# Rescheduling of the summed modulation chunks: per-chunk plan, sum delays, accumulator placement and their ordering waits

A Trainium2 kernel in raw Bass, reviewed for correctness before it was run.

## The reference

~~~python
import math
import jax, jax.numpy as jnp
from jax import lax
import numpy as np
D_MODEL = 1024
BATCH = 1
SEQ = 256
DEPTH = 2
GRID_W = 64
CTX_LEN = 256
EPS = 1e-6
N_BRANCH = 4
BRANCH_W = 512
POOL_GROUPS = 4
POOL_GC = BRANCH_W // POOL_GROUPS
POOL_WINDOWS = (2, 4, 8, 16)
DIFF_HEADS = 4
DIFF_DH = 64
DIFF_DV = BRANCH_W // DIFF_HEADS
DIFF_QBLOCK = 128
ROPE_BASE = 10000.0
SGU_GROUPS = 4
SGU_GC = BRANCH_W // SGU_GROUPS
SGU_CHUNK = 128
NA_HEADS = 8
NA_DH = BRANCH_W // NA_HEADS
NA_WIN_R = 8
NA_WIN_C = 16
N_EXPERTS = 16
EC_CAPACITY = 2
D_EXPERT = 1024
COL_SIZES = (
    DIFF_HEADS * 2 * DIFF_DH,
    BRANCH_W,
    BRANCH_W,
    BRANCH_W,
    DIFF_HEADS * 2 * DIFF_DH,
    BRANCH_W,
    BRANCH_W,
    BRANCH_W,
    BRANCH_W,
    N_BRANCH * D_MODEL,
)
KV_COLS = sum(COL_SIZES[:4])
IN_COLS = sum(COL_SIZES)
kernel_name = "hybrid_gated_branch_dit_block"
def rmsnorm(x, g):
    xf = x.astype(jnp.float32)
    y = xf * lax.rsqrt(jnp.mean(xf * xf, axis=-1, keepdims=True) + EPS)
    return y.astype(x.dtype) * g
def layernorm(x, g):
    xf = x.astype(jnp.float32)
    xc = xf - jnp.mean(xf, axis=-1, keepdims=True)
    y = xc * lax.rsqrt(jnp.mean(xc * xc, axis=-1, keepdims=True) + EPS)
    return y.astype(x.dtype) * g
def modulate(h, shift, scale):
    return h * (1 + scale) + shift
def split_cols(z, sizes):
    offs = np.cumsum(sizes)[:-1]
    return jnp.split(z, [int(o) for o in offs], axis=-1)
def rope_tables(T):
    t = jnp.arange(T)
    row = (t // GRID_W).astype(jnp.float32)
    col = (t % GRID_W).astype(jnp.float32)
    nf = DIFF_DH // 4
    inv = ROPE_BASE ** (-jnp.arange(nf, dtype=jnp.float32) / nf)
    ar = row[:, None] * inv
    ac = col[:, None] * inv
    return (jnp.cos(ar), jnp.sin(ar), jnp.cos(ac), jnp.sin(ac))
def rotate(x, cos, sin):
    x1, x2 = jnp.split(x, 2, axis=-1)
    return jnp.concatenate([x1 * cos - x2 * sin, x1 * sin + x2 * cos], axis=-1).astype(x.dtype)
def rope2d(x, tabs):
    cr, sr, cc, sc = [a[None, :, None, None, :] for a in tabs]
    xr, xcol = jnp.split(x, 2, axis=-1)
    return jnp.concatenate([rotate(xr, cr, sr), rotate(xcol, cc, sc)], axis=-1)
def pool_mixer(z, w_pool, scale):
    B, T, _ = z.shape
    zf = z.reshape(B, T, POOL_GROUPS, POOL_GC).astype(jnp.float32)
    cs = jnp.concatenate([jnp.zeros((B, 1, POOL_GROUPS, POOL_GC), jnp.float32),
                          jnp.cumsum(zf, axis=1)], axis=1)
    t = jnp.arange(T)
    means = []
    for g, w in enumerate(POOL_WINDOWS):
        lo = jnp.clip(t - w // 2, 0, T)
        hi = jnp.clip(t + w // 2, 0, T)
        cnt = (hi - lo).astype(jnp.float32)[None, :, None]
        means.append((cs[:, hi, g] - cs[:, lo, g]) / cnt)
    pooled = jnp.stack(means, axis=2)
    d = (pooled - zf).astype(z.dtype)
    y = jnp.einsum('btgc,gce->btge', d, w_pool)
    return y.reshape(B, T, BRANCH_W) * scale
def compute_lambda(lam_p, lam_init):
    lp = lam_p.astype(jnp.float32)
    return jnp.exp(jnp.sum(lp[0] * lp[1])) - jnp.exp(jnp.sum(lp[2] * lp[3])) + lam_init
def diff_attend(q, k, v, lam, lam_init, g):
    s = jnp.einsum('bqhmd,bkhmd->bhmqk', q, k).astype(jnp.float32) * (DIFF_DH ** -0.5)
    p = jax.nn.softmax(s, axis=-1)
    a = (p[:, :, 0] - lam * p[:, :, 1]).astype(v.dtype)
    o = jnp.einsum('bhqk,bkhe->bqhe', a, v)
    o = rmsnorm(o, g) * (1.0 - lam_init)
    return o.reshape(o.shape[0], o.shape[1], BRANCH_W)
def diff_latent(q, k, v, lam, lam_init, g):
    B, T = q.shape[0], q.shape[1]
    nb = T // DIFF_QBLOCK
    qb = jnp.moveaxis(q.reshape(B, nb, DIFF_QBLOCK, DIFF_HEADS, 2, DIFF_DH), 1, 0)
    ob = lax.map(lambda qi: diff_attend(qi, k, v, lam, lam_init, g), qb)
    return jnp.moveaxis(ob, 0, 1).reshape(B, T, BRANCH_W)
def dense_attend(q, k, v, heads, dh):
    B, Q, _ = q.shape
    K = k.shape[1]
    qh = q.reshape(B, Q, heads, dh)
    kh = k.reshape(B, K, heads, dh)
    vh = v.reshape(B, K, heads, dh)
    s = jnp.einsum('bqhd,bkhd->bhqk', qh, kh).astype(jnp.float32) * (dh ** -0.5)
    p = jax.nn.softmax(s, axis=-1).astype(v.dtype)
    return jnp.einsum('bhqk,bkhd->bqhd', p, vh).reshape(B, Q, heads * dh)
def na_latent(q, k, v, k_ctx, v_ctx, rpb):
    B, T, _ = q.shape
    rows = T // GRID_W
    kr = min(NA_WIN_R, rows)
    grid = lambda a: a.reshape(B, rows, GRID_W, NA_HEADS, NA_DH)
    qg, kg, vg = grid(q), grid(k), grid(v)
    kc = k_ctx.reshape(B, -1, NA_HEADS, NA_DH)
    vc = v_ctx.reshape(B, -1, NA_HEADS, NA_DH)
    cols = np.arange(GRID_W)
    col_start = np.clip(cols - NA_WIN_C // 2, 0, GRID_W - NA_WIN_C)
    col_idx = col_start[:, None] + np.arange(NA_WIN_C)[None, :]
    dc_idx = col_idx - cols[:, None] + (NA_WIN_C - 1)
    nloc = kr * NA_WIN_C
    scale = NA_DH ** -0.5
    def row_fn(args):
        r, q_row = args
        r0 = jnp.clip(r - kr // 2, 0, rows - kr)
        kwin = lax.dynamic_slice_in_dim(kg, r0, kr, axis=1)[:, :, col_idx]
        vwin = lax.dynamic_slice_in_dim(vg, r0, kr, axis=1)[:, :, col_idx]
        dr_idx = r0 + jnp.arange(kr) - r + (NA_WIN_R - 1)
        bias = rpb[:, dr_idx][:, :, dc_idx].transpose(0, 2, 1, 3)
        s_loc = jnp.einsum('bqhd,biqjhd->bhqij', q_row, kwin).astype(jnp.float32) * scale \
            + bias.astype(jnp.float32)[None]
        s_ctx = jnp.einsum('bqhd,bkhd->bhqk', q_row, kc).astype(jnp.float32) * scale
        s = jnp.concatenate([s_loc.reshape(B, NA_HEADS, GRID_W, nloc), s_ctx], axis=-1)
        p = jax.nn.softmax(s, axis=-1).astype(v.dtype)
        p_loc = p[..., :nloc].reshape(B, NA_HEADS, GRID_W, kr, NA_WIN_C)
        p_ctx = p[..., nloc:]
        return jnp.einsum('bhqij,biqjhd->bqhd', p_loc, vwin) + jnp.einsum('bhqk,bkhd->bqhd', p_ctx, vc)
    out = lax.map(row_fn, (jnp.arange(rows), jnp.moveaxis(qg, 1, 0)))
    return jnp.moveaxis(out, 0, 1).reshape(B, T, BRANCH_W)
def sgu_mixer(u, v, g, w_s, b):
    B, T, _ = u.shape
    n = T // SGU_CHUNK
    u = jax.nn.gelu(u)
    v = layernorm(jax.nn.gelu(v), g)
    vr = v.reshape(B, n, SGU_CHUNK, SGU_GROUPS, SGU_GC)
    f = jnp.einsum('gpq,bnqgc->bnpgc', w_s, vr) + b.T[None, None, :, :, None]
    return u * f.reshape(B, T, BRANCH_W)
def merge(branches, gates, w_br, w_out):
    B, T, _ = gates.shape
    br = jnp.stack(branches, axis=2)
    proj = jnp.einsum('btie,ied->btid', br, w_br)
    gsig = jax.nn.sigmoid(gates.reshape(B, T, N_BRANCH, D_MODEL))
    return jnp.sum(gsig * proj, axis=2) @ w_out
def token_mixer(hx, hc, tabs, p, lam, lam_init, with_ctx_out):
    B, T, _ = hx.shape
    w_in = p['w_in']
    dk, dv, nk, nv, dq, nq, pz, su, sv, gz = split_cols(hx @ w_in, COL_SIZES)
    dk_c, dv_c, nk_c, nv_c = split_cols(hc @ w_in[:, :KV_COLS], COL_SIZES[:4])
    dshape = lambda a: a.reshape(a.shape[0], a.shape[1], DIFF_HEADS, 2, DIFF_DH)
    vshape = lambda a: a.reshape(a.shape[0], a.shape[1], DIFF_HEADS, DIFF_DV)
    k_all = jnp.concatenate([dshape(dk_c), rope2d(dshape(dk), tabs)], axis=1)
    v_all = jnp.concatenate([vshape(dv_c), vshape(dv)], axis=1)
    diff_x = diff_latent(rope2d(dshape(dq), tabs), k_all, v_all, lam, lam_init, p['diff_subln_g'])
    na_x = na_latent(nq, nk, nv, nk_c, nv_c, p['na_rpb'])
    pool_x = pool_mixer(pz, p['pool_w'], p['pool_scale'])
    sgu_x = sgu_mixer(su, sv, p['sgu_norm_g'], p['sgu_w'], p['sgu_b'])
    out_x = merge([pool_x, diff_x, sgu_x, na_x], gz, p['w_br'], p['w_out'])
    if not with_ctx_out:
        return out_x, None
    dq_c, nq_c, pz_c, su_c, sv_c, gz_c = split_cols(hc @ w_in[:, KV_COLS:], COL_SIZES[4:])
    diff_c = diff_attend(dshape(dq_c), dshape(dk_c), vshape(dv_c), lam, lam_init, p['diff_subln_g'])
    na_c = dense_attend(nq_c, nk_c, nv_c, NA_HEADS, NA_DH)
    pool_c = pool_mixer(pz_c, p['pool_w'], p['pool_scale'])
    sgu_c = sgu_mixer(su_c, sv_c, p['sgu_norm_g'], p['sgu_w'], p['sgu_b'])
    out_c = merge([pool_c, diff_c, sgu_c, na_c], gz_c, p['w_br'], p['w_out'])
    return out_x, out_c
def ec_moe(h, router_w, w1, w3, w2):
    B, T, D = h.shape
    cap = EC_CAPACITY * T // N_EXPERTS
    aff = jax.nn.softmax((h @ router_w).astype(jnp.float32), axis=-1)
    gate, idx = lax.top_k(jnp.swapaxes(aff, 1, 2), cap)
    xs = jax.vmap(lambda hb, ib: hb[ib])(h, idx)
    hid = jax.nn.silu(jnp.einsum('becd,edf->becf', xs, w1)) * jnp.einsum('becd,edf->becf', xs, w3)
    y = jnp.einsum('becf,efd->becd', hid, w2) * gate[..., None].astype(h.dtype)
    return jax.vmap(lambda ib, yb: jnp.zeros((T, D), h.dtype).at[ib.reshape(-1)].add(yb.reshape(-1, D)))(idx, y)
def setup_inputs(seed: int = 0) -> dict:
    key = jax.random.key(seed)
    ks = jax.random.split(key, 24)
    nrm = lambda k, shape, s: jax.random.normal(k, shape, jnp.float32) * s
    D, L, E, F = D_MODEL, DEPTH, N_EXPERTS, D_EXPERT
    return {
        'x': nrm(ks[0], (BATCH, SEQ, D), 1.0),
        'c': nrm(ks[1], (BATCH, D), 1.0),
        'ctx': nrm(ks[2], (BATCH, CTX_LEN, D), 1.0),
        'c_ctx': nrm(ks[3], (D,), 1.0),
        'w_mod': nrm(ks[4], (L, D, 6 * D), 0.5 * D ** -0.5),
        'b_mod': nrm(ks[5], (L, 6 * D), 0.02),
        'norm1_g': 1.0 + nrm(ks[6], (L, D), 0.02),
        'norm2_g': 1.0 + nrm(ks[7], (L, D), 0.02),
        'w_in': nrm(ks[8], (L, D, IN_COLS), D ** -0.5),
        'pool_w': nrm(ks[9], (L, POOL_GROUPS, POOL_GC, POOL_GC), POOL_GC ** -0.5),
        'pool_scale': 1.0 + nrm(ks[10], (L, BRANCH_W), 0.1),
        'diff_lambda': nrm(ks[11], (L, 4, DIFF_DH), 0.1),
        'diff_subln_g': 1.0 + nrm(ks[12], (L, DIFF_DV), 0.02),
        'sgu_norm_g': 1.0 + nrm(ks[13], (L, BRANCH_W), 0.02),
        'sgu_w': nrm(ks[14], (L, SGU_GROUPS, SGU_CHUNK, SGU_CHUNK), SGU_CHUNK ** -0.5),
        'sgu_b': 1.0 + nrm(ks[15], (L, SGU_GROUPS, SGU_CHUNK), 0.1),
        'na_rpb': nrm(ks[16], (L, NA_HEADS, 2 * NA_WIN_R - 1, 2 * NA_WIN_C - 1), 0.1),
        'w_br': nrm(ks[17], (L, N_BRANCH, BRANCH_W, D), BRANCH_W ** -0.5),
        'w_out': nrm(ks[18], (L, D, D), D ** -0.5),
        'router_w': nrm(ks[19], (L, D, E), D ** -0.5),
        'moe_w1': nrm(ks[20], (L, E, D, F), D ** -0.5),
        'moe_w3': nrm(ks[21], (L, E, D, F), D ** -0.5),
        'moe_w2': nrm(ks[22], (L, E, F, D), F ** -0.5),
        'final_g': 1.0 + nrm(ks[23], (D,), 0.02),
    }
def reference(x, c, ctx, c_ctx, w_mod, b_mod, norm1_g, norm2_g, w_in, pool_w, pool_scale,
              diff_lambda, diff_subln_g, sgu_norm_g, sgu_w, sgu_b, na_rpb, w_br, w_out,
              router_w, moe_w1, moe_w3, moe_w2, final_g):
    T = x.shape[1]
    tabs = rope_tables(T)
    silu_c = jax.nn.silu(c)
    silu_cc = jax.nn.silu(c_ctx)
    x_lat, x_ctx = x, ctx
    for l in range(DEPTH):
        last = l == DEPTH - 1
        lam_init = 0.8 - 0.6 * math.exp(-0.3 * l)
        p = {'w_in': w_in[l], 'pool_w': pool_w[l], 'pool_scale': pool_scale[l],
             'diff_subln_g': diff_subln_g[l], 'sgu_norm_g': sgu_norm_g[l], 'sgu_w': sgu_w[l],
             'sgu_b': sgu_b[l], 'na_rpb': na_rpb[l], 'w_br': w_br[l], 'w_out': w_out[l]}
        lam = compute_lambda(diff_lambda[l], lam_init)
        sh1, sc1, g1, sh2, sc2, g2 = jnp.split(silu_c @ w_mod[l] + b_mod[l], 6, axis=-1)
        csh1, csc1, cg1, csh2, csc2, cg2 = jnp.split(silu_cc @ w_mod[l] + b_mod[l], 6, axis=-1)
        hx = modulate(rmsnorm(x_lat, norm1_g[l]), sh1[:, None], sc1[:, None])
        hc = modulate(rmsnorm(x_ctx, norm1_g[l]), csh1, csc1)
        mix_x, mix_c = token_mixer(hx, hc, tabs, p, lam, lam_init, not last)
        x_lat = x_lat + g1[:, None] * mix_x
        hx2 = modulate(rmsnorm(x_lat, norm2_g[l]), sh2[:, None], sc2[:, None])
        x_lat = x_lat + g2[:, None] * ec_moe(hx2, router_w[l], moe_w1[l], moe_w3[l], moe_w2[l])
        if not last:
            x_ctx = x_ctx + cg1 * mix_c
            hc2 = modulate(rmsnorm(x_ctx, norm2_g[l]), csh2, csc2)
            x_ctx = x_ctx + cg2 * ec_moe(hc2, router_w[l], moe_w1[l], moe_w3[l], moe_w2[l])
    return rmsnorm(x_lat, final_g)
_drawn_inputs = setup_inputs
def setup_inputs(seed=0):
    import zlib
    import numpy as np
    out = dict(_drawn_inputs(seed))
    spreads = {}
    factors = {'norm1_g': 5.33,
     'norm2_g': 5.848,
     'diff_lambda': 3.451,
     'diff_subln_g': 8.0,
     'sgu_norm_g': 8.0,
     'sgu_b': 3.22,
     'na_rpb': 8.0,
     'final_g': 2.908}
    for name, (base, spread) in spreads.items():
        noise = np.random.default_rng([zlib.crc32(name.encode()), seed]).standard_normal(out[name].shape)
        drawn = base * np.exp(spread * noise) if base else spread * noise
        out[name] = __import__('jax').numpy.asarray(drawn.astype(out[name].dtype))
    for name, factor in factors.items():
        out[name] = (out[name] * factor).astype(out[name].dtype)
    return out
~~~

## The kernel before

This version passed the check below.

Parts that the change does not touch are left out, as marked.

~~~python
import math
from contextlib import ExitStack
import numpy as np
import concourse.bass as bass
from concourse import mybir
D = 1024
T = 256
L = 2
GRID_W = 64
NBR = 4
E = 16
CAP = 2 * T // E
NA_C = 16
RPB_R, RPB_C = 15, 31
POOL_W = (2, 4, 8, 16)
EPS = 1e-6
KD = D // 128
MQ = 256
PQ = D // MQ
NEG = -1.0e30
NSLOT = 6
ESLOT = 6
EARLY_SLOTS = 3
EXTRA = (2, 3)
EARLY_LOADS = ((), ((6, 5), (17, 2), (21, 8), (26, 0)))
PIECES = 4
GROUPS = [("su", "f", 3584), ("sv", "t", 4096), ("pz", "f", 3072), ("dk", "f", 0), ("dv", "t", 512),
          ("nk", "f", 1024), ("nv", "t", 1536), ("dq", "f", 2048), ("nq", "f", 2560)]
KV = ("dk", "dv", "nk", "nv")
GATE_COL = 4608
AUX = ("rope", "f", "pool")
POOL_AFTER = (("dq", 2), ("dq", 3), ("nq", 0), ("nq", 1))
NW = 4 * len(GROUPS)
NC_ALL = NW + NBR * KD + KD
MERGE_ORDER = (0, 2, 1, 3)
KV_CHUNKS = 4 * (1 + max(i for i, g in enumerate(GROUPS) if g[0] in KV))
C_ID, C_SELC = 0, 128
C_FIRST = 136
C_PERM = 136
C_COS, C_SIN = 264, 520
C_TRI, C_ONE = 776, 904
C_IOTA, C_MASK = 1032, 1064
C_CNT = 1128
C_ALL = C_CNT + 4 * 16
P_POOLW, P_SGUW, P_RW, P_SGUB, P_LAM = 0, 512, 1024, 1152, 1664
P_PSC, P_SUBG, P_SGUG = 1920, 1924, 1925
P_ALL = 1929
S_N1, S_N2, S_C, S_B = 0, 16, 32, 48
S_ALL = S_B + 4 * KD * L
# ... lines 50 to 92 left out
def w_units(l):
    units, later, nw, na, nt = [], [], 0, 0, 0
    for i, (name, kind, col) in enumerate(GROUPS):
        wide = name in KV or streams(l) == 2
        tiles = 4 if wide else 2
        for ch in range(4):
# ... lines 99 to 103 left out
            else:
                units.append(dict(kind="part", name=name, ch=ch, q=q, banks=[(nw + m) % 4 for m in range(tiles)]))
                if ch == 3:
                    for m in range(tiles):
                        nt += m < tiles - 1
                        units.append(dict(kind="tile", name=name, m=m, q=q, bank=(nw + m) % 4, last=m == tiles - 1,
                                          sums=nt, by="act" if name == "sv" or m % 2 else "dve"))
                    nw += tiles
            for u in later:
# ... lines 113 to 116 left out
                later.append(dict(kind="rope", name=name, pair=ch // 2, by="dve"))
            if (name, ch) in POOL_AFTER:
                later.append(dict(kind="pool", name="pz", g=POOL_AFTER.index((name, ch)), by="act"))
            if name == "dk":
                later.append(dict(kind="f", name="su", g=ch, by="dve"))
    units += [dict(u, bank=4 + (na + n) % 3) for n, u in enumerate(later)]
    return by_engine(units)
def splits_here(u):
    return u["kind"] == "w" or (u["kind"] == "part" and u["ch"] < 3) or (u["kind"] == "tile" and u["last"])
def attention_blocks(l):
    return [(kind, s, qt, h) for kind in ("diff", "na") for s in range(streams(l)) for qt in range(2)
            for h in range(4)]
def attention_slots(l):
    return len(attention_blocks(l)) + 6
def tr_units(l):
    blocks = attention_blocks(l)
    nb = len(blocks)
    units = []
    for i in range(attention_slots(l)):
        if i >= 7 and (i - 7) % 4 == 0 and (i - 7) // 4 < nb // 8:
            units.append(dict(kind="o", g=(i - 7) // 4, by="act", slot=i))
        if 0 <= i - 1 < nb:
            units.append(dict(kind="p", b=i - 1, a=0, by="act", slot=i))
            if blocks[i - 1][0] == "na":
                units.append(dict(kind="p", b=i - 1, a=1, by="dve", slot=i))
    for t, u in enumerate(units):
        u["t"] = t
    return by_engine(units)
def summed_mods(l):
    return [(l, 3), (l, 4), (l, 2)] + ([(l + 1, 0), (l + 1, 1)] if l + 1 < L else [])
def late_mod(l):
    return [(l, 5)]
def chunk_plan(l):
    by_q, by_n = {}, {}
    if l == 0:
        for a in range(3):
            for k in range(KD):
                by_q[1 + 10 * a + k] = [(a, k)]
        todo = [(a, k) for a in (3, 4) for k in range(KD)]
        for n in range(NBR * KD // 2, NBR * KD):
            by_n[n] = [todo.pop(0) for _ in range(min(1 + n % 2, len(todo)))]
    else:
        todo = [(a, k) for a in range(3) for k in range(KD)]
        for q in range(KV_CHUNKS - 16, KV_CHUNKS):
            by_q[q] = [todo.pop(0) for _ in range(1 + q % 2)]
        assert not todo
    return by_q, by_n
def sum_plan(l):
    parts, plan = summed_mods(l), []
    for at_ in chunk_plan(l):
        sums, turns, cols = {}, {}, {}
        for u, chunks in at_.items():
            for a, k in chunks:
                if k == KD - 1:
                    sums[u + 2] = a
                    if parts[a][1] % 3 < 2:
                        turns[u + 4] = a
                    if parts[a][1] % 3 == 1:
                        cols[u + 5] = a
        plan.append((sums, turns, cols))
    return plan
def merge_steps(l):
    half, slots = NBR * KD // 2, attention_slots(l)
    steps = []
    for n in range(2 * half):
        u = dict(n=n, p=n // KD, v=n % KD, att=[])
        if n < half:
            u["att"] = list(range(n * slots // half, (n + 1) * slots // half))
        steps.append(u)
    return steps
def unit_events(u):
    events = [("gates", 0), ("gates", 1), ("proj", None)]
    n, k, order = len(u["att"]), len(events), []
    for i, e in enumerate(events):
        order.append(e)
        order += [("att", u["att"][j]) for j in range(n) if (j + 1) * k // n - 1 == i]
    return order
def paired(v, k):
    return v.rearrange("t (j p r) -> t j r p", p=128, r=4)[:, k // 4, k % 4, :]
def build(nc, A, out):
    f32, f32r = mybir.dt.float32, mybir.dt.float32r
    ACT = mybir.ActivationFunctionType
    ALU = mybir.AluOpType
    AX = mybir.AxisListType
    ds = bass.ds
    ctx = ExitStack()
    with ctx:
        def sb(name, shape, dt=f32, where=ctx):
            return where.enter_context(nc.sbuf_tensor(name, shape, dt))
        def signal(name, *per_layer):
            return Signal(ctx.enter_context(nc.semaphore(name)), list(per_layer))
        def counter(name):
            return ctx.enter_context(nc.semaphore(name))
        ring_par = sb("ring_par", [128, 8192])
# ... lines 211 to 217 left out
        x = x_work[:, 0:4 * D].rearrange("p (a b) -> p a b", a=4)
        work = x_work[:, 4 * D:].rearrange("p (a b) -> p a b", a=9)
        arena = sb("arena", [128, 8, 2048])
        nab_all = sb("nab", [128, 8 * 6 * GRID_W])
        cst = sb("cst", [128, C_ALL])
        stay = sb("stay", [128, S_ALL])
# ... lines 224 to 246 left out
        PS = ctx.enter_context(nc.psum_tensor("PS", [128, 8, 512], f32))
# ... lines 248 to 256 left out
        branches = unit_of(0, 4).rearrange("p (i k t) -> p i k t", i=NBR, k=4)
        nab = nab_all[:, :].rearrange("p (h n) -> p h n", h=8)
        split_hi = {2: 4, 1: 5, 3: 4}
        br_hi_of = [{i: arena_r[:, u, :].rearrange("p (k t) -> p k t", k=4) for i, u in split_hi.items()},
# ... lines 261 to 264 left out
        wbr_early = arena_r[:, 6, :].rearrange("p (a b c) -> p a b c", a=2, b=2)
        wbr_late = nab_r[:, 0:2048].rearrange("p (a b c) -> p a b c", a=2, b=2)
        x_flat = x[:, :, :].rearrange("p a b -> p (a b)")
        mT = [x_flat[:, :].rearrange("p (k t) -> p k t", k=KD),
              unit_of(2, 2).rearrange("p (k t) -> p k t", k=KD)[:, :, T:]]
        by_stream = hTr[:, :, :, :].rearrange("p a k t -> p (a k t)").rearrange("p (s a k t) -> p s a k t", s=2, a=2, k=KD)
        def tokens_of(l, part, k, t0, t1):
            if l == 0:
                return hTr[:, part, k, t0:t1]
            if t1 - t0 > T:
                return by_stream[:, :, part, k, :]
            return by_stream[:, t0 // T, part, k, t0 % T:t0 % T + t1 - t0]
        def stream_of(l, part, ks, s):
            return hTr[:, part, ks, s * T:(s + 1) * T] if l == 0 else by_stream[:, s, part, ks, :]
        g1b = unit_of(6).rearrange("p (a b) -> p a b", a=2)
        htmp = unit_of(6).rearrange("p (a b) -> p a b", a=4)
        g2r = unit_of(7)[:, 0:D]
        xn = work[:, 0:8, :].rearrange("p (m a) b -> p m (a b)", m=4)
        xT = xn
        def at_tile(m):
            return (m + 2) % 4
        sq_junk = nab_all[:, 2048:3072]
        espace = [unit_of(0, 2), unit_of(2, 2), unit_of(4, 2), e_wr[:, :, :].rearrange("p a b -> p (a b)"),
                  e_h[:, 0:2, :].rearrange("p a b -> p (a b)"), e_h[:, 2:4, :].rearrange("p a b -> p (a b)")]
        xspace = [ring_par[:, 0:4096], ring_par[:, 4096:8192], x_work[:, 2 * D:2 * D + 4096]]
        xsT = unit_of(6)[:, 0:1024].rearrange("p (a b) -> p a b", a=KD)
        hid = unit_of(6)[:, 1024:2048]
        sil = unit_of(7)[:, 1024:2048]
        toks = sil
        hidT = nab_all[:, 0:1024].rearrange("p (a b) -> p a b", a=KD)
        ysb = nab_all[:, 1024:2048]
        late_w = nab_all[:, 0:2048].rearrange("p (a b) -> p a b", a=2)
        def weighted(l, a, s):
            if l:
                return nab_all[:, a * D:(a + 1) * D]
            if a < 3:
                return nab_all[:, s * D:(s + 1) * D]
            if a == 4 and s == 1:
                return nab_all[:, 2 * D:3 * D]
            first = 2 * s if a == 3 else 4
            return work[:, first:first + 2, :].rearrange("p a b -> p (a b)")
        combT = nab_all[:, 2048:2304].rearrange("p (a b) -> p a b", a=2)
        selg = nab_all[:, 2560:2816].rearrange("p (a b) -> p a b", a=2)
        afR = unit_of(6)[0:32, 256:768].rearrange("p (a b) -> p a b", a=2)
        top = unit_of(6)[0:32, 768:800]
        fin_out = unit_of(0, 1)
        fin_gain = e_wr[:, 0, 0:D]
        ident = cst[:, C_ID:C_ID + 128]
        cosT, sinT = cst[:, C_COS:C_COS + T], cst[:, C_SIN:C_SIN + T]
        iota1 = cst[:, C_IOTA:C_IOTA + CAP]
        ss, ms, rstd = small[:, 0:4], small[:, 4:8], small[:, 8:12]
        half = small[:, 12:16]
        nmx = small[:, 16:20].rearrange("p (a b) -> p a b", a=2)
        rs = small[:, 20:24].rearrange("p (a b) -> p a b", a=2)
        rr = small[:, 24:32].rearrange("p (a b) -> p a b", a=4)
        lam = small[:, 32:40]
        subg = small[:, 40:41]
        oss, oms, orstd = small[:, 44:48], small[:, 48:52], small[:, 52:56]
        vst = small[:, 56:80].rearrange("p (a b) -> p a b", a=4)
        vmv = small[:, 80:88].rearrange("p (a b) -> p a b", a=4)
        vms, vrstd = small[:, 88:92], small[:, 92:96]
        rmx, rsum, rinv = small[:, 128:132], small[:, 132:136], small[:, 136:140]
        p_t = work[:, 0:4, :].rearrange("p (a b) c -> p a b c", a=2)
        at = work[:, 4:6, :]
        on = work[:, 6, :]
        sgt = work[:, 7:9, :]
        mix_tmp = lambda c: unit_of(7)[:, 512 * (c % 4):512 * (c % 4) + 512]
        NT = [2 * streams(l) for l in range(L)]
        norms = [(0, 0, 2), (0, 1, streams(0)), (1, 0, 2), (1, 1, streams(1)), (2, 0, 1)]
        loaded = [counter(f"slot_loaded{i}") for i in range(NSLOT)]
        late_loaded = [counter(f"late_loaded{i}") for i in range(KD - NSLOT)]
        e_loaded = [counter(f"expert_loaded{i}") for i in range(ESLOT)]
        e_freed = [counter(f"expert_freed{i}") for i in range(ESLOT)]
# ... lines 338 to 349 left out
        SUMMED = [len(summed_mods(l)) for l in range(L)]
        MODS = [SUMMED[l] + len(late_mod(l)) for l in range(L)]
        MS = [MOD0 + MODS[0], MODS[1]]
        BY_Q, BY_N = [list(v) for v in zip(*[chunk_plan(l) for l in range(L)])]
        PLAN_Q, PLAN_N = [list(v) for v in zip(*[sum_plan(l) for l in range(L)])]
        mod_step = signal("mod_step", KD * (MOD0 + 1), KD)
        mod_taken = signal("mod_taken", *[KD * n for n in SUMMED])
        mod_total = signal("mod_total", *SUMMED)
        def first_summed(l):
            return MOD0 if l == 0 else 0
# ... lines 360 to 363 left out
        scale_cols = counter("scale_cols")
        mod_ready = signal("mod_ready", 3, 1)
        MODULATED = [(0, 1), (0, 3), (0, 2), (1, 1)]
        NGD = [32 * streams(l) for l in range(L)]
        gate_store = nc.dram_tensor("gate_store", (L, 2, 2, PQ, MQ), f32).ap()
        gate_stored = signal("gate_stored", *[16 * 2 * streams(l) for l in range(L)])
        gate_loaded = signal("gate_loaded", *NGD)
        NGS = [streams(l) for l in range(L)]
# ... lines 372 to 378 left out
        NN = [2 * n for _, _, n in norms]
# ... lines 380 to 392 left out
        WU = [w_units(l) for l in range(L)]
        aux_sum = signal("aux_sum", *[sum(u["kind"] in AUX for u in us) for us, _ in WU])
        tile_sum = signal("tile_sum", *[max(u.get("sums", 0) for u in us) for us, _ in WU])
        w_act = signal("w_act", *[n["act"] for _, n in WU])
        w_dve = signal("w_dve", *[n["dve"] for _, n in WU])
# ... lines 398 to 406 left out
        BL = [attention_blocks(l) for l in range(L)]
        NB = [len(b) for b in BL]
        TU = [tr_units(l) for l in range(L)]
# ... lines 410 to 412 left out
        probs = signal("probs", *NB)
        tr_made = signal("tr_made", *[len(u) for u, _ in TU])
        at_act = signal("at_act", *[n["act"] for _, n in TU])
        at_dve = signal("at_dve", *[n["dve"] for _, n in TU])
        pv = signal("pv", *NB)
        NG = [n // 4 for n in NB]
# ... lines 419 to 422 left out
        NM = NBR * KD
# ... lines 424 to 427 left out
        HALF = NM // 2
        SPLIT = KD
# ... lines 430 to 438 left out
        POOL_ADDS = [(0, 1, 2, 5) if n == 4 else (0,) for n in NT]
        DVE_ADDS = [[c for c in range(2 * n) if c not in POOL_ADDS[l]] for l, n in enumerate(NT)]
        mix_x_pool = signal("mix_x_pool", *[len(cs) for cs in POOL_ADDS])
        mix_x_dve = signal("mix_x_dve", *[len(cs) for cs in DVE_ADDS])
        ACT_COPIES = [[m for m in range(n) if n == 2 or m != n - 2] for n in NT]
        turned_x = signal("turned_x", *[2 * n for n in NT])
        turned_act = signal("turned_act", *[len(ms) for ms in ACT_COPIES])
        turned_dve = signal("turned_dve", *[2 * n - len(ACT_COPIES[l]) for l, n in enumerate(NT)])
        shift_logits = signal("shift_logits", 1, 1)
        shift_spread = signal("shift_spread", 1, 1)
# ... lines 449 to 463 left out
        GE = [128 // (CAP * streams(l)) for l in range(L)]
        NP = [E // g for g in GE]
# ... lines 466 to 498 left out
        def uses(l, s):
            return len(range(s, 6 * E - EXTRA[l], ESLOT))
        def in_halves(l, s):
            return sum(e_place(l, 5 * GE[l] + g, False)[1] == s for g in range(GE[l]))
# ... lines 503 to 508 left out
        MERGE = [merge_steps(l) for l in range(L)]
        items, item_at = [], {}
        def item(kind, l, idx, release):
            item_at[kind, l, idx] = (len(items) % NSLOT, len(items) // NSLOT)
            items.append((kind, l, idx, release))
        def branch_items(n):
# ... lines 515 to 527 left out
        for l in range(L):
# ... lines 529 to 537 left out
            for k in range(2, KD):
                item("chunk", l, NW + NM + k, w_lo.at(l, NW + NM + k + 1))
            for n in range(len(late_mod(l))):
                for k in range(NSLOT):
                    mod_item(l, done + MODS[l] - 1, k)
        def mod_of(l, n):
            if l == 0:
                if n < MOD0:
                    return 0, 1 - n
                n -= MOD0
            return (summed_mods(l) + late_mod(l))[n]
        block = ctx.enter_context(nc.Block())
        def tr_banks(l):
# ... lines 551 to 579 left out
        def _(sync):
# ... lines 581 to 616 left out
            def spread_gates(l, n):
                ml, part = mod_of(l, n)
                NS = streams(ml)
# ... lines 620 to 631 left out
            for n, (kind, l, idx, _) in enumerate(items):
                if kind == "chunk" and idx == NW + 3:
                    gates_out[n] = (l, first_summed(l) + summed_mods(l).index((l, 2)))
                if kind == "chunk" and idx == NW + HALF + 7:
                    gates_back[n] = (l, first_summed(l) + summed_mods(l).index((l, 2)))
            sync.dma_start(stay[:, :], A["stay"]).then_inc(consts_loaded, 16)
            sync.dma_start(cst[:, 0:C_FIRST], A["cst"][:, 0:C_FIRST]).then_inc(consts_loaded, 16)
# ... lines 639 to 645 left out
            for l in range(L):
                end = max(n for n, it in enumerate(items) if it[1] == l) + 1
                late = end - NSLOT * len(late_mod(l))
                G = GE[l]
                def rows_of(i, n):
                    return experts[n // (2 * G)][l, ds(i * (G * 2) + (n % G * 2 + n // G % 2), 1), :, :]\
                        .rearrange("k p n -> p (k n)")
                def load_slot(i, n, first, pieces=1, c=0):
# ... lines 654 to 661 left out
                    elif first and turn == 0:
                        sync.wait_ge(*(projs.at(l, 3 * KD), m_lo.at(l, KD), pv.at(l, NB[l]), mix_sum.at(l, 2 * NT[l]),
                                       mix_sum.at(l, 2 * NT[l]), chunk_sum.at(l, KV_CHUNKS))[s])
                    else:
                        sync.wait_ge(e_freed[s], i * G + (freed_before(l, s) + turn))
# ... lines 667 to 733 left out
        def _(pe):
# ... lines 735 to 753 left out
                col = 256 + 32 * (part // 3) + 16 * (part % 3)
                turned = PS[:, 7, col:col + 16].rearrange("p (j c s) -> p c j s", j=PQ, c=2)
                for c in range(2):
                    half_row = modp[:, n % 2, c::2] if part > 2 else modp[:, n % 2, c * 128:(c + 1) * 128]
                    i = mm(turned[:, c, :, :], half_row, cst[:, C_SELC:C_SELC + 8], True, True)
                if l == 0 and n == 0:
                    i.then_inc(scale_cols, 1)
                elif part % 3 == 1 or (l == 0 and n < MOD0):
                    i.then_inc(mod_cols.sem, 1)
            def mod_chunk(l, n, k):
                if ("mod", l, KD * n + k) in item_at:
                    w = take(("mod", l, KD * n + k))
                else:
                    pe.wait_ge(late_loaded[k - NSLOT], 16 * (l + 1))
                    w = late_w[:, k - NSLOT, :]
                if k == 0 and n:
                    pe.wait_ge(*mod_part.at(l, n))
                mod_products(l, n, cond[:, k, :], w, k == 0, k == KD - 1).then_inc(mod_step.sem, 1)
            def mod_products(l, n, stationary, w, first, last):
                o = PS[:, mod_bank(l, n), 0:MQ]
                by_fours = w.rearrange("q (a p b c) -> q a b p c", a=2, b=2, c=2)
                for j in range(PQ):
                    if mod_of(l, n)[1] in (3, 4):
                        dst = o[32 * j:32 * j + 32, :].rearrange("q (p c) -> q p c", c=2)
                        src = by_fours[:, j // 2, j % 2, :, :]
                    else:
                        dst, src = o[32 * j:32 * j + 32, :], w[:, j * MQ:(j + 1) * MQ]
                    i = nc.tensor.matmul(dst, stationary, src, start=first, stop=last,
                                         tile_position=(0, 32 * j), skip_group_check=True)
                return i
            def mod_sum(l, a):
                n = first_summed(l) + a
                pe.wait_ge(*mod_taken.at(l, KD * (a + 1)))
                if n:
                    pe.wait_ge(*mod_part.at(l, n))
                ns = mod_streams(l, a)
                for s in range(ns):
                    i = mod_products(l, n, ones_of[:, s, :], weighted(l, a, s), s == 0, s == ns - 1)
                i.then_inc(mod_total.sem, 1)
            def mod_work(l, plan, u):
                sums, turns, _ = plan[l]
                if u in turns:
                    mod_post(l, first_summed(l) + turns[u])
                if u in sums:
                    mod_sum(l, sums[u])
            def transposes(l, banks):
                for s, kp in banks:
                    pe.wait_ge(*xn_ready.at(2 * l, 1 + max(tile_order(2 * l).index(2 * s + j) for j in range(2))))
                    for kk in range(2):
                        for j in range(2):
                            k = 2 * kp + kk
                            i = nc.tensor.transpose(PS[:, 4 * s + kp, kk * T + j * 128:kk * T + (j + 1) * 128],
                                                    xn[:, at_tile(2 * s + j), k * 128:(k + 1) * 128], ident)
                    i.then_inc(xt_ready.sem, 1)
            pe.wait_ge(consts_loaded, 32)
            pe.wait_ge(cond_ready, 2)
            pe.wait_ge(half_ready, 4)
            def keep_warm(n, bank):
                for _ in range(n):
                    mm(PS[:, bank, 0:128], ident, ident, True, True)
            for k in range(KD):
                mod_chunk(0, 0, k)
                if k > 2:
                    transposes(0, tr_banks(0)[k - 3:k - 2])
            mod_chunk(0, 1, 0)
            mod_post(0, 0)
            for k in range(1, KD):
                keep_warm(2, 5)
                mod_chunk(0, 1, k)
            transposes(0, tr_banks(0)[5:6])
            mod_post(0, 1)
            keep_warm(4, 6)
            pe.wait_ge(*mod_ready.at(0, 1))
            for l in range(L):
                NS = streams(l)
# ... lines 829 to 852 left out
                for u in units:
# ... lines 854 to 860 left out
                    if u["kind"] == "part":
                        q = u["q"]
                        pe.wait_ge(*w_lo.at(l, q + 1))
                        for m, bank in enumerate(u["banks"]):
                            if u["ch"] == 0:
                                free(bank)
                            for kk in range(2):
                                k = 2 * u["ch"] + kk
                                i = three(PS[:, bank, :], wr[:, q % 2, 0, kk * 512:(kk + 1) * 512],
                                          wr[:, q % 2, 1, kk * 512:(kk + 1) * 512], tokens_of(l, 0, k, m * 128, (m + 1) * 128),
                                          tokens_of(l, 1, k, m * 128, (m + 1) * 128), k == 0, k == KD - 1, True)
                            if m == len(u["banks"]) - 1:
                                i.then_inc(chunk_sum.sem, 1)
                            elif u["ch"] == 3:
# ... lines 875 to 986 left out
                for u in MERGE[l]:
                    n, j, v = u["n"], NW + u["n"], u["v"]
                    mod_work(l, PLAN_N, n)
                    for what, arg in unit_events(u):
# ... lines 991 to 1018 left out
                        else:
                            attention(arg)
                pe.wait_ge(*mod_ready.at(l, 3 if l == 0 else 1))
                def output(k, m):
                    j = NW + NM + k
# ... lines 1024 to 1057 left out
                LB = logits_bank(l)
# ... lines 1059 to 1079 left out
                quarters(0, 1, range(NT[l]), lambda m, k: par[:, P_RW + k * E:P_RW + (k + 2) * E],
                         lambda m, k: modB[:, 1, m // 2, k:k + 1]).then_inc(shift_logits.sem, 1)
                pe.wait_ge(*turned_act.at(l, len(ACT_COPIES[l])))
                pe.wait_ge(*turned_dve.at(l, 2 * NT[l] - len(ACT_COPIES[l])))
                row_logits(range(NT[l])).then_inc(logitsT.sem, 1)
                pe.wait_ge(*shift_spread.at(l, 1))
# ... lines 1086 to 1114 left out
                G = GE[l]
                W = G * CAP
# ... lines 1117 to 1234 left out
        def _(act):
# ... lines 1236 to 1282 left out
            def modulate(l, upto):
                act.wait_ge(*mod_ready.at(*MODULATED[l]))
                for t in range(0, upto, 2):
                    part_modulated(l, t)
# ... lines 1287 to 1302 left out
            for l in range(L):
                NS = streams(l)
# ... lines 1305 to 1314 left out
                for u in units:
# ... lines 1316 to 1329 left out
                    if u["kind"] == "tile":
                        act.wait_ge(*(chunk_sum.at(l, u["q"] + 1) if u["last"] else tile_sum.at(l, u["sums"])))
                        o, w = region[u["name"]][:, u["m"], :], 512
                    else:
# ... lines 1334 to 1512 left out
        def _(pool):
# ... lines 1514 to 1518 left out
            def load_bias(l):
                pool.dma_start(nab_all[:, :], A["na_rpb"][l]).then_inc(bias_loaded, 16)
            def inverse_root(sq, mean, root, n, scale, ready):
                step(pool.tensor_scalar(mean[:, 0:n], sq, scale, EPS, ALU.mult, ALU.add))
# ... lines 1523 to 1540 left out
            for l in range(L):
                NS = streams(l)
# ... lines 1543 to 1569 left out
                PW = T + 16
                za, zb = (work[:, 2 * i_:2 * i_ + 2, :].rearrange("p a b -> p (a b)")[:, 0:2 * PW].rearrange(
                    "p (s t) -> p s t", s=2) for i_ in (0, 1))
                for g, w in enumerate(POOL_W):
# ... lines 1574 to 1590 left out
                    pool.wait_ge(*pooled.at(l, g + 1))
                pool.wait_ge(*mod_total.at(l, 3))
                load_bias(l)
                pool.wait_ge(bias_loaded, 16 * (l + 1))
                tb = nab[:, :, :].rearrange("p h (i c) -> p (h i) c", c=GRID_W)
                for h in range(8):
                    th = tb[:, 6 * h:6 * h + 6, :]
                    ins = pool.tensor_tensor(th, th, cst[:, C_MASK:C_MASK + GRID_W].unsqueeze(1).broadcast_to([128, 6, GRID_W]),
                                             ALU.add)
                ins.then_inc(bias_masked.sem, 1)
                for g in range(NG[l] // 2):
                    pool.wait_ge(*o_mean.at(l, g + 1))
                    pool.tensor_tensor(orstd, oms, half, ALU.pow).then_inc(o_rstd.sem, 1)
                for c in POOL_ADDS[l]:
                    m, h = c // 2, c % 2
                    pool.wait_ge(*mix_gated.at(l, c + 1))
                    xs_ = x[:, m, h * 512:(h + 1) * 512]
                    pool.tensor_tensor(xs_, xs_, mix_tmp(c), ALU.add).then_inc(mix_x_pool.sem, 1)
                norm_roots(2 * l + 1, NS)
            for m in range(2):
                pool.wait_ge(*mean_done.at(4, m + 1))
                pool.tensor_tensor(rstd[:, m:m + 1], ms[:, m:m + 1], half[:, 0:1], ALU.pow).then_inc(rstd_done.sem, 1)
        @block.vector
        def _(dve):
            steps = [0]
            def step(ins):
                steps[0] += 1
                ins.then_inc(dve_step, 1)
                dve.wait_ge(dve_step, steps[0])
            def low(l, j):
                if j >= NC_ALL:
                    return
                slot, _ = item_at["chunk", l, j]
                dve.wait_ge(*w_hi.at(l, j + 1))
                nc.vector.tensor_tensor(wr[:, j % 2, 1, :], ring[:, slot, :], wr[:, j % 2, 0, :].bitcast(f32),
                                        ALU.subtract).then_inc(w_lo.sem, 1)
            def accumulate(l, a, k):
                key = ("mod", l, KD * (first_summed(l) + a) + k)
                slot, use = item_at[key]
                dve.wait_ge(loaded[slot], 16 * (use + 1))
                if l == 0 and k == 0 and a in (1, 2):
                    dve.wait_ge(*mod_total.at(l, a))
                if l == 0 and k == 0 and a > 2:
                    dve.wait_ge(*pv.at(l, NB[l]))
                if k:
                    dve.wait_ge(*mod_taken.at(l, KD * a + k))
                for s in range(mod_streams(l, a)):
                    o, c = weighted(l, a, s), cond[:, k, s:s + 1]
                    if k == 0:
                        i = nc.vector.tensor_scalar(o, ring[:, slot, :], c, None, ALU.mult)
                    else:
                        i = nc.vector.scalar_tensor_tensor(out=o, in0=ring[:, slot, :], scalar=c, in1=o,
                                                           op0=ALU.mult, op1=ALU.add)
                i.then_inc(mod_taken.sem, 1)
            def mod_work(l, plan, u):
                sums, _, cols = plan[l]
                if u in sums:
                    mod_out(l, first_summed(l) + sums[u])
                if u in cols:
                    ml, part = summed_mods(l)[cols[u]]
                    mod_columns(l, ml, part // 3, (2 if part > 2 else 3) if l == 0 else 1)
            def mod_out(l, n):
                part = mod_of(l, n)[1]
                if first_summed(l) <= n < MS[l] - 1:
                    dve.wait_ge(*mod_total.at(l, n - first_summed(l) + 1))
                else:
                    dve.wait_ge(*mod_step.at(l, step_of(l, n, KD - 1)))
                if l == 0 and n == MS[l] - 2:
                    dve.wait_ge(*gate_stored.at(l, 16 * NGS[l]))
                if part % 3 < 2:
                    nc.vector.tensor_copy(modp[:, n % 2, :], PS[:, mod_bank(l, n), 0:MQ]).then_inc(mod_part.sem, 1)
                    return
                dve.wait_ge(gate_bias_loaded[l], 16)
                nc.vector.tensor_tensor(modp[:, n % 2, :], PS[:, mod_bank(l, n), 0:MQ], bm[:, part // 3, :], ALU.add)\
                    .then_inc(mod_part.sem, 1)
            def turned_columns(norm, a):
                c = 256 + 32 * norm + 16 * a
# ... lines 1668 to 1676 left out
            def shift_columns(ml, norm):
                b = S_B + KD * (4 * ml + 2 * norm)
                nc.vector.tensor_tensor(modB[:, norm, :, :], turned_columns(norm, 0),
                                        stay[:, b:b + KD].unsqueeze(1).broadcast_to([128, 2, KD]), ALU.add)\
                    .then_inc(mod_ready.sem, 1)
            def mod_columns(l, ml, norm, sec):
                dve.wait_ge(*mod_cols.at(l, sec))
# ... lines 1684 to 1714 left out
            def modulate(l, upto):
                dve.wait_ge(*mod_ready.at(*MODULATED[l]))
                if l == 0:
                    part_modulated(l, 1)
# ... lines 1719 to 1759 left out
            for l in range(L):
                NS = streams(l)
# ... lines 1762 to 1788 left out
                for u in units:
# ... lines 1790 to 1797 left out
                    if u.get("by") == "dve":
                        bank = PS[:, u["bank"], :]
                        if u["kind"] == "rope":
                            dve.wait_ge(*aux_sum.at(l, n_aux))
                            two = region[u["name"]][:, 2 * u["pair"]:2 * u["pair"] + 2, 0:T]
                            turned = work[:, 4, :].rearrange("p (a b) -> p a b", a=2)
                            sin2, cos2 = (v.unsqueeze(1).broadcast_to([128, 2, T]) for v in (sinT, cosT))
                            step(nc.vector.tensor_tensor(turned, bank.rearrange("p (a b) -> p a b", a=2), sin2, ALU.mult))
# ... lines 1806 to 1808 left out
                        elif u["kind"] == "f":
                            g = u["g"]
                            dve.wait_ge(*aux_sum.at(l, n_aux))
                            b_ = par[:, P_SGUB + g * 128:P_SGUB + (g + 1) * 128].unsqueeze(1).broadcast_to([128, 2 * NS, 128])
                            t_ = work[:, 5, 0:tok]
                            step(nc.vector.scalar_tensor_tensor(
                                out=t_.rearrange("p (m q) -> p m q", q=128),
# ... lines 1816 to 1820 left out
                        else:
                            if u["kind"] == "tile":
                                dve.wait_ge(*(chunk_sum.at(l, u["q"] + 1) if u["last"] else tile_sum.at(l, u["sums"])))
                                o, w = region[u["name"]][:, u["m"], :], 512
                            else:
# ... lines 1826 to 1921 left out
                EARLY = 2
# ... lines 1923 to 1971 left out
                for k in range(2, KD):
                    low(l, NW + NM + k)
                dve.wait_ge(*mod_ready.at(*MODULATED[2 + l]))
                rw = par[:, P_RW:P_RW + KD * E].rearrange("p (k e) -> p k e", k=KD)
                for s in range(NS):
# ... lines 1977 to 2026 left out
                RE = NS * E
# ... lines 2028 to 2114 left out
                G = GE[l]
# ... lines 2116 to 2165 left out
def layout(inputs):
    a = {k: np.ascontiguousarray(np.asarray(v)) for k, v in inputs.items()}
    cols = lambda v, n: np.ascontiguousarray(v.reshape(n, 128).T)
    fours = lambda v: np.ascontiguousarray(v.reshape(2, 128, 4).transpose(1, 0, 2).reshape(128, KD))
    wide = lambda v: np.broadcast_to(v.reshape(1, -1), (128, v.size))
    par = np.zeros((L, 128, P_ALL), np.float32)
    stay = np.zeros((128, S_ALL), np.float32)
    for l in range(L):
# ... lines 2174 to 2177 left out
        par[l, :, P_RW:P_RW + KD * E] = a["router_w"][l].reshape(2, 128, 4, E).transpose(1, 0, 2, 3).reshape(128, KD * E)
        par[l, :, P_PSC:P_PSC + 4] = cols(a["pool_scale"][l], 4)
        par[l, :, P_SUBG:P_SUBG + 1] = cols(a["diff_subln_g"][l], 1)
        par[l, :, P_SGUG:P_SGUG + 4] = cols(a["sgu_norm_g"][l], 4)
        stay[:, S_N1 + KD * l:S_N1 + KD * (l + 1)] = cols(a["norm1_g"][l], KD)
        stay[:, S_N2 + KD * l:S_N2 + KD * (l + 1)] = fours(a["norm2_g"][l])
        for n, part in enumerate((0, 1, 3, 4)):
            b = S_B + KD * (4 * l + n)
            v = a["b_mod"][l, part * D:(part + 1) * D]
            stay[:, b:b + KD] = fours(v) if part > 2 else cols(v, KD)
    gate_bias = np.zeros((L, 128, 2, MQ), np.float32)
    for n, part in enumerate((2, 5)):
        v = a["b_mod"][:, part * D:(part + 1) * D].reshape(L, PQ, MQ)
        for s in range(2):
            gate_bias[:, s::32, n, :] = v
    stay[:, S_C:S_C + KD] = cols(a["c"][0], KD)
    stay[:, S_C + KD:S_C + 2 * KD] = cols(a["c_ctx"], KD)
    d = {n: a[n] for n in ("x", "ctx", "w_mod", "w_out", "moe_w1", "moe_w3", "moe_w2")}
    d.update(w_in=input_blocks(a["w_in"]), w_br=branch_blocks(a["w_br"]), na_rpb=position_bias(a["na_rpb"]))
    d.update(par=par, stay=stay, cst=shape_constants(), gate_bias=gate_bias, final_g=np.ascontiguousarray(wide(a["final_g"])))
    return d
def kernel(**inputs):
# ... lines 2200 to 2203 left out
    aps = {k: nc.dram_tensor(f"in_{k}", v.shape, mybir.dt.from_np(v.dtype), kind="ExternalInput").ap()
           for k, v in arrays.items()}
    out = nc.dram_tensor("out", (1, T, D), mybir.dt.float32, kind="ExternalOutput").ap()
# ... lines 2207 to 2210 left out
~~~

## The change

The change moves the vector engine's weighted sums of `w_mod` earlier in the projection phase. In layer 0 the first two parts are packed into chunks 1 to 11, and part 1 gets its own accumulators in `nab_all[:, 2 * D:3 * D]` and `work[:, 6:8, :]`, so it no longer waits for part 0 to be summed. In layer 1 the 24 products finish two chunks earlier, and each sum is taken three chunks after its last product, so the tensor engine stalls less. An explicit wait on `mod_ready` orders the gate part's sum after the columns of the previous part have been read.

~~~diff
--- before.py
+++ after.py
@@ -148,32 +148,35 @@
     return [(l, 5)]
 def chunk_plan(l):
     by_q, by_n = {}, {}
     if l == 0:
-        for a in range(3):
-            for k in range(KD):
-                by_q[1 + 10 * a + k] = [(a, k)]
+        todo = [(a, k) for a in range(2) for k in range(KD)]
+        for q in range(1, KV_CHUNKS // 2):
+            if todo:
+                by_q[q] = [todo.pop(0) for _ in range(min(1 + q % 2, len(todo)))]
+        for k in range(KD):
+            by_q[21 + k] = [(2, k)]
         todo = [(a, k) for a in (3, 4) for k in range(KD)]
         for n in range(NBR * KD // 2, NBR * KD):
             by_n[n] = [todo.pop(0) for _ in range(min(1 + n % 2, len(todo)))]
     else:
         todo = [(a, k) for a in range(3) for k in range(KD)]
-        for q in range(KV_CHUNKS - 16, KV_CHUNKS):
-            by_q[q] = [todo.pop(0) for _ in range(1 + q % 2)]
+        for q in range(KV_CHUNKS - 16, KV_CHUNKS - 2):
+            by_q[q] = [todo.pop(0) for _ in range(1 if 12 < q < 17 else 2)]
         assert not todo
     return by_q, by_n
 def sum_plan(l):
-    parts, plan = summed_mods(l), []
+    parts, plan, wait = summed_mods(l), [], 2 + l
     for at_ in chunk_plan(l):
         sums, turns, cols = {}, {}, {}
         for u, chunks in at_.items():
             for a, k in chunks:
                 if k == KD - 1:
-                    sums[u + 2] = a
+                    sums[u + wait] = a
                     if parts[a][1] % 3 < 2:
-                        turns[u + 4] = a
+                        turns[u + wait + 2] = a
                     if parts[a][1] % 3 == 1:
-                        cols[u + 5] = a
+                        cols[u + wait + 3] = a
         plan.append((sums, turns, cols))
     return plan
 def merge_steps(l):
     half, slots = NBR * KD // 2, attention_slots(l)
@@ -296,10 +299,12 @@
         late_w = nab_all[:, 0:2048].rearrange("p (a b) -> p a b", a=2)
         def weighted(l, a, s):
             if l:
                 return nab_all[:, a * D:(a + 1) * D]
-            if a < 3:
+            if a in (0, 2):
                 return nab_all[:, s * D:(s + 1) * D]
+            if a == 1:
+                return nab_all[:, 2 * D:3 * D] if s == 0 else work[:, 6:8, :].rearrange("p a b -> p (a b)")
             if a == 4 and s == 1:
                 return nab_all[:, 2 * D:3 * D]
             first = 2 * s if a == 3 else 4
             return work[:, first:first + 2, :].rearrange("p a b -> p (a b)")
@@ -785,8 +790,10 @@
                 n = first_summed(l) + a
                 pe.wait_ge(*mod_taken.at(l, KD * (a + 1)))
                 if n:
                     pe.wait_ge(*mod_part.at(l, n))
+                if a == 2:
+                    pe.wait_ge(*mod_ready.at(*MODULATED[2 + l]))
                 ns = mod_streams(l, a)
                 for s in range(ns):
                     i = mod_products(l, n, ones_of[:, s, :], weighted(l, a, s), s == 0, s == ns - 1)
                 i.then_inc(mod_total.sem, 1)
@@ -1627,10 +1634,10 @@
             def accumulate(l, a, k):
                 key = ("mod", l, KD * (first_summed(l) + a) + k)
                 slot, use = item_at[key]
                 dve.wait_ge(loaded[slot], 16 * (use + 1))
-                if l == 0 and k == 0 and a in (1, 2):
-                    dve.wait_ge(*mod_total.at(l, a))
+                if l == 0 and k == 0 and a == 2:
+                    dve.wait_ge(*mod_total.at(l, 1))
                 if l == 0 and k == 0 and a > 2:
                     dve.wait_ge(*pv.at(l, NB[l]))
                 if k:
                     dve.wait_ge(*mod_taken.at(l, KD * a + k))
~~~

## The check

The check is the build for the chip, then a run in the instruction-level simulator with its race detector on. The run must end, and the outputs must be finite and agree with the reference within bounds. The ways it can end:

A. it passes
B. a data race: two accesses to the same memory (SBUF, PSUM or DRAM) that nothing orders, a PSUM bank conflict among them
C. a semaphore race: a wait that different increments can meet, or an increment or clear that is not ordered with a wait and can change what the wait sees
D. deadlock or hang: instructions wait on each other for ever, whether the build finds the cycle, the simulator stops, or the run times out
E. NaN or inf turns up in an output or on the way
F. wrong values: finite, but they differ from the reference by more than the check allows
G. a read of memory that was never written or still holds another tile's data, or an access out of bounds
H. the build refuses the kernel: no space, an operand or instruction that the hardware rules do not allow, or a check of the builder such as low-precision accumulation
I. the chip stops the program with an error

## The review, before the run

**Plan arithmetic.** `KV_CHUNKS` is 28.
- Layer 0: odd chunks take two products and even chunks one. Part 0 ends at q=5 and part 1 at q=11, where `min` leaves one. Part 2 stays at 21..28. With `wait`=2 the sums fall at 7, 13 and 30, the turns at 9 and 15, and the columns at 16.
- Layer 1: q=12 takes two, 13..16 one each, 17..25 two each, so 2+4+18=24 and `assert not todo` holds. The parts end at 17, 21 and 25. With `wait`=3 the sums fall at 20, 24 and 28, the turns at 22 and 26, and the columns at 27.
- No dictionary key collides and none exceeds 35. The `by_n` plan is unchanged, because layer 0 keeps `wait`=2.

**Accumulators, layer 0.**
- Parts 0 and 2 share `nab_all[:, 0:2D]`. Part 2's first write waits `mod_total.at(l, 1)`, which is the tensor engine's completed sum of part 0.
- Part 1 uses `nab_all[:, 2D:3D]`, which is also `sq_junk`. The first norm's squares do not write it; they feed rstd, `xn`, the transposes and chunk 0, all before q=6.
- Part 1, stream 1 uses `work[:, 6:8]`, which is `xn` tile 3. Its readers are the transposes. The vector engine's `low` waits on `w_hi`. For the `wr` double buffer to hold, `w_hi` must follow chunk sums that come after every transpose.
- The visible projection-phase users of `work` are rows 0:4 (`za`, `zb`), 4 (`turned`) and 5 (`t_`). `on` (row 6) and `sgt` (7:9) belong to attention and merge, after the sum at q=13.
- `load_bias` overwrites all of `nab_all` only after `mod_total.at(l, 3)`, so all three sums have been read. Part 4's reuse of 2D:3D still waits for all of `pv`.

**PSUM bank 7.**
- The visible projection and auxiliary units use banks 0..3 and 4..6. The turned columns lie at 256 and up in bank 7.
- `mod_bank` is not shown. A sum there writes columns 0:256, which leaves the turned data but could collide with the vector engine's column read.
- In layer 1 the columns are at 27 and the next sum at 28. The new `pe.wait_ge(*mod_ready.at(*MODULATED[2 + l]))` closes that gap. The targets are (0,2) and (1,1), the increments made by `shift_columns` at 16 and 27.
- Earlier sums wait on `mod_part`, except layer 1's first, where `n` is 0.

**Deadlock.**
- The tensor engine at unit 28 waits for vector work of unit 27, which needs the turn at 26. At unit 30 in layer 0 it waits for unit 16, which needs the turn at 15. Both point backwards.
- `mod_out` at a unit needs the tensor engine's sum at the same unit, and that sum needs products finished two or three chunks before.

**Ring of six.**
- Layer 0's 2,1,2,1 density is what layer 1 used before.
- Layer 1 now has runs of two products per chunk. If chunk q is followed by its two products, chunk q+2 lies six items after chunk q. It therefore needs chunk q released by `w_lo`, which happens before `low` of q+2. The slack is smaller but positive.
- The item order itself is not shown.

**`modp`.** Writes alternate on `n % 2`. The layer 0 turn at 9 precedes the sum at 30, and the layer 1 turn at 22 precedes the sum at 28. The buffer is therefore read before it is rewritten.

**Counts.** `mod_taken`, `mod_total`, `mod_cols` and `mod_ready` keep their totals. Products stay in (a, k) order, and each accumulation after the first waits for its predecessor.

**Shapes and numerics.** `work[:, 6:8, :]` flattens to 1024 fp32 columns, the form part 3 already uses. Operand values and summation order are unchanged.

**Least trusted.** `work[:, 6:8]` during q=6..13. A hidden temporary there, in the GELU of `sv` or the pooling, would race. The declared names and the rows taken by `za`, `turned` and `t_` suggest there is none.

Chances: A 0.81, B 0.08, C 0.01, D 0.05, E 0.01, F 0.02, G 0.01, H 0.01, I 0.00.

Forecast: A

## The result

The version passed the check. It also gave the right result on a Trainium2 chip.

## An earlier try

An earlier version of this change failed with a data race:

~~~text
PsumBankConflict: PSUM bank conflict (core 0): DVE READ(PS) and the earlier PE WRITE(PS) both use PSUM bank 7, partitions 0-31, and nothing orders them: the earlier instruction is PE instruction #5350 and engine DVE is only synchronized with PE instructions through #5349. Two engines may not access one 2048-byte PSUM bank within the same 32-partition quadrant at the same time, reads included and whether or not their bytes overlap (here partitions 0-31 on PE and 0-127 on DVE): the bank is one single-ported RAM per partition and the hardware does not arbitrate. On trn2 the NEFF runs to completion and NRT reports TRAINIUM_NC_ERROR_TYPE_PSUM_COLLISION (NRT_EXEC_COMPLETED_WITH_ERR, code 1004), a colliding read can return corrupted data and a colliding Activation or DVE write is mostly dropped; measured for every pairing of a PE write, an Activation read or write and a DVE read or write in one block, clean across quadrants and across banks. Order the two with a semaphore wait, or put them on different banks. (neuron-cc's scheduler fences such pairs, in a pass concourse does not run; Tile serializes the accesses to each PSUM bank.)
[cut]
~~~

From that version to this one:

~~~diff
--- before.py
+++ after.py
@@ -785,18 +785,20 @@
                         dst, src = o[32 * j:32 * j + 32, :], w[:, j * MQ:(j + 1) * MQ]
                     i = nc.tensor.matmul(dst, stationary, src, start=first, stop=last,
                                          tile_position=(0, 32 * j), skip_group_check=True)
                 return i
             def mod_sum(l, a):
                 n = first_summed(l) + a
                 pe.wait_ge(*mod_taken.at(l, KD * (a + 1)))
                 if n:
                     pe.wait_ge(*mod_part.at(l, n))
+                if a == 2:
+                    pe.wait_ge(*mod_ready.at(*MODULATED[2 + l]))
                 ns = mod_streams(l, a)
                 for s in range(ns):
                     i = mod_products(l, n, ones_of[:, s, :], weighted(l, a, s), s == 0, s == ns - 1)
                 i.then_inc(mod_total.sem, 1)
             def mod_work(l, plan, u):
                 sums, turns, _ = plan[l]
                 if u in turns:
                     mod_post(l, first_summed(l) + turns[u])
                 if u in sums:
~~~

## Which parts matter

Each of these was run through the same check:

- the change without its part at lines 171 to 175 (from `sums[u + 2] = a`) of the kernel before: passed the check
- the change without its part at lines 789 to 1632 (from `ns = mod_streams(l, a)`) of the kernel before: failed with a data race ("PsumBankConflict: PSUM bank conflict (core 0): DVE READ(PS) and the earlier PE WRITE(PS) both use PSUM bank 7, partitions 0-31, and nothing orders them: the earlier instruction is PE instruction #5350 and engine DVE is only synchronized with PE instructions through #5349. Two engines may not access one 2048-byte PSUM bank within the same 32-partition quadrant at the same time, reads included and whether or not their bytes overlap (here partitions 0-31 on PE and 0-127 on DVE): the bank is one single-ported RAM per partition and the hardware does not arbit")

## Why

**Bank 7: the turned columns against the next sum.** The tensor engine writes the turned columns to `PS[:, 7, col:col + 16]`, with `col` at 288 and 304 for `w_mod` parts 3 and 4. The vector engine reads them in `scale_columns` and `shift_columns`, and `shift_columns`, the later of the two, increments `mod_ready`. The gate part's `mod_sum` is the next sum after that read.

In layer 1 the 24 products end at chunks 17, 21 and 25. With `wait` = 3 the sums fall at 20, 24 and 28. Part 1's turn falls at 26 and its column read at 27, so one unit separates the read from the next sum's writes. In layer 0 the read is at 16 and that sum at 30.

The writes go to columns 0:256 and the read lies at 288 and up, so no byte overlaps. The Trainium skill's page "PSUM — Partial Sum Buffer" says engines collide per bank and 32-partition quadrant, whatever the address.

The existing `pe.wait_ge(*mod_part.at(l, n))` covers the copy out of the previous sum in `mod_out`, not the later column read. The wait on `mod_taken` covers the products, and in layer 1 the last of them is now at chunk 25, also before the read at 27. The new `pe.wait_ge(*mod_ready.at(*MODULATED[2 + l]))` does, with targets (0, 2) and (1, 1).

**What the runs decide.** The earlier try differs only in lacking this wait. It failed with `PsumBankConflict` on bank 7, a DVE read of partitions 0-127 against a PE write of partitions 0-31. The write fits the `j` = 0 matmul of `mod_products`. The part left out at lines 789 to 1632 spans both the wait and the `accumulate` condition, and that run gave the same message. The earlier try is therefore what isolates the wait.

**The delay is not the protection.** Without the edit at lines 171 to 175 the layer 1 column read is at 26 and the sum at 27, still one unit apart, and that version passed. Setting `wait` to 3 is not needed for correctness here. Its effect on time is not run.

**The wait cannot close a cycle.** The read at unit 27 needs the tensor engine's turn at unit 26, which comes before the wait at unit 28. In layer 0 the turn at 15 and the read at 16 precede the wait at 30. A wait placed before the turn it depends on would hang (not run).

**Accumulators.** In layer 0 part 2 reuses part 0's `nab_all[:, 0:2D]` and waits `mod_total.at(l, 1)`, the completed sum of part 0. Part 1 now has separate memory, so it needs no such wait. `load_bias` waits `mod_total.at(l, 3)` before it overwrites `nab_all`. Had part 1 kept the shared columns while `a in (1, 2)` became `a == 2`, part 0 could have been overwritten before its sum (not run).

**`work[:, 6:8, :]`.** These rows are also tile 3 of `xn`. Part 1's first product is at chunk 6, and the run's race detector found nothing there. A start early enough to meet the transposes would conflict (not run).

**`modp`.** Parts 0 and 2 share a half. `mod_out` for part 2 waits `mod_total`, which the tensor engine raises after part 0's turn in its own order.

**Not settled.** The message names no layer; layer 1 is inferred. In layer 0 the read at 16 comes before part 2's products at 21 to 28, which the sum's `mod_taken` wait covers. `mod_bank` is not shown; that it can be bank 7 follows from the message. In the kernel before, the layer 1 read was at 27 and the sum at 29, and that passed without the wait. There the gate part's last product was also at chunk 27, so the `mod_taken` wait may have ordered the two; the order within a unit, and so the semaphore that did it, is not shown. The accumulator placement and the denser ring use were not run separately.

## On a chip

The result states that this version also gave the right values on a Trainium2 chip, so the pass is confirmed for that run; speed is not shown. The earlier try has no chip run shown: by the tool message and the Trainium skill's page "PSUM — Partial Sum Buffer", such a collision would let the program finish with an error status and could return wrong reads, because the hardware does not arbitrate.

## The review in hindsight

The forecast of A was right. The deciding step was: "In layer 1 the columns are at 27 and the next sum at 28. The new `pe.wait_ge(*mod_ready.at(*MODULATED[2 + l]))` closes that gap." The earlier try, which lacks only that wait and failed on bank 7, agrees with this. The review also saw that a write to columns 0:256 could collide with a read at 256 and up, though no byte is shared. Its check that the wait points backwards, with the turn at 26 and the read at 27, closed the deadlock question.

The ranking gave least trust to `work[:, 6:8]`, where the run found nothing; the place that broke in the earlier try was bank 7, which the review had closed by the new wait. What it left out is why the wait became necessary. Working the same plan for the kernel before gives a column read at 27 and a sum at 29. The gate part's last product moves from 27 to 25, ahead of the read, so the `mod_taken` wait does not cover the read any more than `mod_part` does. That comparison would have pointed to the reschedule as the source of the need for a new wait.

The statement that the first norm's work is done "all before q=6" quotes no waiting line. The pass agrees with it, but the review did not prove it.

## What to carry to other kernels

When a schedule is tightened, list each PSUM bank that two engines share and compare the distance between read and write before and after, and name the wait that orders each pair. An ordering that held at the old distance may have rested on unrelated waits. Judge conflicts by bank and quadrant, not by columns, and put a semaphore wait on the actual last reader: here the wait on the copy out did not cover the later column read. A larger delay is no substitute for a wait; the version with the larger delay and no wait failed, and the one with the smaller delay and the wait passed.
